# A change to a kernel

A Trainium2 kernel in Tile for eight cores. Each change is traced through the code before it is run; then its result is given, and at the end why.

## The inputs

From the reference program:

~~~python
D_MODEL = 1024
BATCH = 1
SEQ = 256
DEPTH = 1
HGRN_HEADS = 8
HGRN_DK = D_MODEL // HGRN_HEADS
HGRN_DV = D_MODEL // HGRN_HEADS
HGRN_CHUNK = 64
MOBA_HEADS = 8
MOBA_HD = D_MODEL // MOBA_HEADS
MOBA_BLOCK = 256
MOBA_TOPK = 3
MOBA_QCHUNK = 16
ROPE_THETA = 10000.0
D_FF = ((8 * D_MODEL + 3 * 256 - 1) // (3 * 256)) * 256
N_PROJ = 2 * HGRN_HEADS * HGRN_DK + 2 * HGRN_HEADS * HGRN_DV + 3 * MOBA_HEADS * MOBA_HD + 2 * D_MODEL
DN_ALPHA = (2.0 * DEPTH) ** 0.25
DN_BETA = (8.0 * DEPTH) ** -0.25
LN_EPS = 1e-5
RMS_EPS = 1e-6
kernel_name = 'hybrid_hgrn2_moba_deepnorm'
_drawn_inputs = setup_float32
def setup_float32(seed: int = 0) -> dict:
    key = jax.random.key(0)
    ks = jax.random.split(key, 16)
    def nrm(k, shape, scale):
        return jax.random.normal(k, shape, jnp.float32) * scale
    d_a = HGRN_HEADS * HGRN_DV
    d_b = MOBA_HEADS * MOBA_HD
    return {
        'x': nrm(ks[0], (BATCH, SEQ, D_MODEL), 1.0),
        'w_in': nrm(ks[1], (DEPTH, D_MODEL, N_PROJ), D_MODEL ** -0.5),
        'lb_logits': nrm(ks[2], (DEPTH + 1, HGRN_HEADS * HGRN_DK), 0.1),
        'hgrn_norm_w': 1.0 + nrm(ks[3], (DEPTH, d_a), 0.02),
        'w_branch_a': nrm(ks[4], (DEPTH, d_a, D_MODEL), d_a ** -0.5),
        'w_branch_b': nrm(ks[5], (DEPTH, d_b, D_MODEL), d_b ** -0.5),
        'b_gate': nrm(ks[6], (DEPTH, 2 * D_MODEL), 0.1),
        'w_out': nrm(ks[7], (DEPTH, D_MODEL, D_MODEL), D_MODEL ** -0.5 * DN_BETA),
        'ln1_w': 1.0 + nrm(ks[8], (DEPTH, D_MODEL), 0.02),
        'ln1_b': nrm(ks[9], (DEPTH, D_MODEL), 0.02),
        'w_ffn_in': nrm(ks[10], (DEPTH, D_MODEL, 2 * D_FF), D_MODEL ** -0.5),
        'w_ffn_down': nrm(ks[11], (DEPTH, D_FF, D_MODEL), D_FF ** -0.5 * DN_BETA),
        'ln2_w': 1.0 + nrm(ks[12], (DEPTH, D_MODEL), 0.02),
        'ln2_b': nrm(ks[13], (DEPTH, D_MODEL), 0.02),
    }
def setup_float32(seed=0):
    import zlib
    import numpy as np
    out = dict(_drawn_inputs(seed))
    spreads = {}
    factors = {'lb_logits': 8.0,
     'hgrn_norm_w': 24.97,
     'b_gate': 7.994,
     'ln1_w': 2.88,
     'ln1_b': 2.726,
     'ln2_w': 24.012,
     'ln2_b': 22.881,
     'w_branch_b': 3.19}
    for name, (base, spread) in spreads.items():
        noise = np.random.default_rng([zlib.crc32(name.encode()), seed]).standard_normal(out[name].shape)
        drawn = base * np.exp(spread * noise) if base else spread * noise
        out[name] = jnp.asarray(drawn.astype(out[name].dtype))
    for name, factor in factors.items():
        out[name] = (out[name] * factor).astype(out[name].dtype)
    return out
def setup_inputs():
    return {k: jnp.asarray(v).astype(jnp.bfloat16) for k, v in setup_float32(0).items()}
~~~

## The kernel

This version passes the check below.

~~~python
import numpy as np
import ml_dtypes
import concourse.bass as bass
import concourse.tile as tile
from concourse import mybir
from concourse.replica_groups import get_hbm_peer
BF = mybir.dt.bfloat16
F32 = mybir.dt.float32
A = mybir.AluOpType
AF = mybir.ActivationFunctionType
AX8 = ("core_a", "core_b", "hbm")
GROUP = [list(range(8))]
D = 1024
S = 256
NK = 8
FF = 2816
FC = FF // 8
ALPHA = 2.0 ** 0.25
LN_EPS = 1e-5
RMS_EPS = 1e-6
SCALE = 128 ** -0.5
LB_MIN = 5e-5
def input_shard_spec():
    return {
        "lb_logits": (None, AX8),
        "hgrn_norm_w": (None, AX8),
        "w_branch_a": (None, None, AX8),
        "w_branch_b": (None, None, AX8),
        "w_out": (None, None, AX8),
        "w_ffn_down": (None, AX8, None),
    }
def _rope_tables():
    half = 64
    inv = 10000.0 ** (-np.arange(half, dtype=np.float64) / half)
    ang = np.arange(S, dtype=np.float64)[None, :] * inv[:, None]
    c, s = np.cos(ang), np.sin(ang)
    t = np.concatenate([np.concatenate([c, c], 0), np.concatenate([-s, s], 0)], 1) * 128 ** -0.25
    return t.astype(ml_dtypes.bfloat16)
def _block_ones():
    i = np.arange(128) // 8
    return (i[:, None] == i[None, :]).astype(np.float32) / 1024
def kernel(tc: tile.TileContext, ins: dict, outs: list) -> None:
    nc = tc.nc
    V, SC, P, T, SY = nc.vector, nc.scalar, nc.gpsimd, nc.tensor, nc.sync
    out = outs[0]
    rope_d = nc.inline_tensor(_rope_tables(), name="rope_tab")
    bo_d = nc.inline_tensor(_block_ones(), name="blk_ones")
    with tc.sbuf_pool(name="sb", bufs=1) as sb, tc.psum_pool(name="ps", bufs=7) as pp, \
            tc.psum_pool(name="wp", bufs=1) as wpool:
        def tl(shape, dt, name):
            return sb.tile(shape, dt, name=name)
        def ps(name, dt=F32):
            n = 512 if dt == F32 else 1024
            return pp.tile([128, n], dt, name=name, tag="ps")
        xn = tl([128, 2, D], BF, "xn")
        xsrc = ins["x"][0].rearrange("(a p) d -> p a d", p=128)
        vrow = tl([32, 128], BF, "vrow")
        lrow = tl([2, 128], BF, "lrow")
        wz = tl([128, 512], BF, "wz")
        V.memset(vrow[:], 0.0)
        V.memset(wz[:], 0.0)
        SY.dma_start(out=lrow[:], in_=ins["lb_logits"][:, :])
        for a in range(2):
            SC.dma_start(out=xn[:, a, :], in_=xsrc[:, a, :])
        pid = SY.partition_id()
        wr = ins["w_in"][0].rearrange("(k p) n -> p k n", p=128)
        G_HQ, G_HF, G_HI, G_HG, G_MQ, G_MK, G_MV, G_GA, G_GB = range(9)
        wt = {}
        pair, odd = (pid >> 1).with_bounds(max_val=3), pid & 1
        def load_group(g):
            t = tl([128, NK, 128], BF, f"w{g}")
            SY.dma_start(out=t[:], in_=wr[:, :, bass.ds(pid * 128 + g * 1024, 128)])
            wt[g] = t
        def load_pair(g0, g1):
            t = tl([128, NK, 256], BF, f"w{g0}")
            SY.dma_start(out=t[:], in_=wr[:, :, bass.ds(pair * 256 + odd * ((g1 - g0) * 1024) + g0 * 1024, 256)])
            wt[g0] = t
        load_group(G_HF)
        load_group(G_HQ)
        rope = tl([128, 2, S], BF, "rope")
        load_pair(G_MQ, G_MK)
        load_pair(G_HI, G_MV)
        SY.dma_start(out=rope[:], in_=rope_d[:, :].rearrange("p (c t) -> p c t", c=2))
        load_group(G_HG)
        SY.dma_start(out=vrow[0:8, :], in_=ins["ln1_w"][0].rearrange("(r c) -> r c", c=128))
        SY.dma_start(out=vrow[8:16, :], in_=ins["ln1_b"][0].rearrange("(r c) -> r c", c=128))
        SY.dma_start(out=vrow[16:17, :], in_=ins["hgrn_norm_w"][:, :])
        SY.dma_start(out=vrow[17:19, :],
                     in_=ins["b_gate"][0, bass.ds(pair * 256 + odd * 1024, 256)].rearrange("(a n) -> a n", a=2))
        SY.dma_start(out=vrow[21:22, :], in_=ins["ln1_w"][:, bass.ds(pid * 128, 128)])
        load_pair(G_GA, G_GB)
        wb = {}
        def load_w(nm, gate):
            t = tl([128, NK, 128], BF, nm + "_t")
            if gate:
                gate(t[0:1, 0, 0:1])
            SY.dma_start(out=t[:], in_=ins[nm][0].rearrange("(p k) n -> p k n", k=NK))
            wb[nm] = t
        xown = tl([128, 2, 128], BF, "xown")
        def v_gate(ap):
            V.memset(ap, 0.0)
        def load_branch():
            load_w("w_branch_a", v_gate)
            load_w("w_branch_b", v_gate)
        def load_out():
            SC.activation(xown[0:1, 0, 0:1], wz[0:1, 0:1], AF.Copy)
            SY.dma_start(out=xown[:], in_=xsrc[:, :, bass.ds(pid * 128, 128)])
            load_w("w_out", None)
        wfi = tl([128, NK, 2, FC], BF, "wfi")
        wfd = tl([128, 3, D], BF, "wfd")
        bo = tl([128, 128], F32, "bo")
        lnv = tl([128, 4, 128], BF, "lnv")
        wfsrc = ins["w_ffn_in"][0].rearrange("(k p) n -> p k n", p=128)
        def load_wfi(k, n, gate=True):
            if gate:
                SC.activation(wfi[0:1, k:k + n, 0, 0:1], wz[0:1, 0:n].unsqueeze(2), AF.Copy)
            for i in range(k, k + n):
                SY.dma_start(out=wfi[:, i], in_=wfsrc[:, i, :].rearrange("p (j f) -> p j f", j=2)
                             [:, :, bass.ds(pid * FC, FC)])
        def load_wfd():
            V.memset(wfd[0:1, 0, 0:1], 0.0)
            SY.dma_start(out=wfd[:, 0:2, :], in_=ins["w_ffn_down"][0, 0:256].rearrange("(k p) n -> p k n", p=128))
            V.memset(wfd[0:1, 2, 0:1], 0.0)
            SY.dma_start(out=wfd[0:96, 2, :], in_=ins["w_ffn_down"][0, 256:352])
        def load_tail():
            V.memset(bo[0:1, 0:1], 0.0)
            SY.dma_start(out=bo[:], in_=bo_d[:, :])
            for i, nm in enumerate(("ln1_w", "ln1_b", "ln2_w", "ln2_b")):
                v = ins[nm][0].rearrange("(j c) -> j c", c=128)
                V.memset(lnv[0:1, i, 0:1], 0.0)
                SY.dma_start(out=lnv[:, i, :], in_=v.unsqueeze(0).broadcast_to([16, 8, 128]))
        ident = tl([128, 128], BF, "ident")
        P.memset(ident[:], 1.0)
        P.affine_select(out=ident[:], in_=ident[:], compare_op=A.is_equal, fill=0.0, base=0,
                        pattern=[[-1, 128]], channel_multiplier=1)
        mneg = tl([128, 128], BF, "mneg")
        P.memset(mneg[:], 0.0)
        P.affine_select(out=mneg[:], in_=mneg[:], compare_op=A.is_ge, fill=-30000.0, base=0,
                        pattern=[[-1, 128]], channel_multiplier=1)
        m01 = tl([128, 128], BF, "m01")
        P.memset(m01[:], 1.0)
        P.affine_select(out=m01[:], in_=m01[:], compare_op=A.is_ge, fill=0.0, base=0,
                        pattern=[[1, 128]], channel_multiplier=-1)
        zrow = wz[0:1, 0:128]
        cst = tl([128, 8], F32, "cst")
        P.memset(cst[:, 0:1], 0.0)
        P.memset(cst[:, 1:2], LN_EPS)
        P.memset(cst[:, 2:3], -0.5)
        P.memset(cst[:, 3:4], RMS_EPS)
        P.memset(cst[:, 4:5], 40.0)
        H = range(2)
        yaA = [tl([128, NK, 128], BF, f"yaA{h}") for h in H]
        ybA = [tl([128, NK, 128], BF, f"ybA{h}") for h in H]
        gA = [tl([128, NK, 128], BF, f"gA{h}") for h in H]
        rA = [tl([128, NK, 128], BF, f"rA{h}") for h in H]
        stA = [tl([128, NK, 2], F32, f"stA{h}") for h in H]
        rO = [tl([128, 128], BF, f"rO{h}") for h in H]
        pA = [tl([128, NK, 128], BF, f"pA{h}") for h in H]
        oA = [tl([128, D], BF, f"oA{h}") for h in H]
        QK, HV, GG = [tl([128, 2, S], BF, n) for n in ("QK", "HV", "GG")]
        shared = [t[:] for l in ((QK, HV, GG), yaA, ybA, gA, rA, stA, rO, pA, oA) for t in l]
        with tc.collective(replica_groups=GROUP, shared_outs=shared, sems=21) as cc:
            sems = list(cc.sems)
            def bcast(i, dst, src, **kw):
                inc = cc.remote_dma_broadcast_einops(dst, src, remote_sem=sems[i], **kw)
                cc.wait_inc(sems[i], inc, acquire=[dst])
            ET = mybir.EngineType
            def swap(i, dst, src):
                for arm in tc.SwitchCoreId([ET.Pool], n=128):
                    e = arm.logical % 2
                    peer = get_hbm_peer(arm.pa)
                    to = ((0x00ff, 1 - e, peer.peer_routing_id, peer.peer_pid),
                          (0xff00, e, arm.pa.rid, arm.pa.pnc))
                    cc.remote_dma_fused(
                        [bass.RemoteDMATransfer(
                            dma_engine_mask=m, srcs=[bass.Src(src[:, a, :])],
                            dsts=[bass.Dst(dst[:, e, :], rid=rid, pnc=pnc, write_sem=sems[i].sem)])
                            for m, a, rid, pnc in to], local_sem=sems[20])
                    cc.wait_inc(sems[20], 16, acquire_for_writing=[src[:]])
                cc.wait_inc(sems[i], 16, acquire=[dst[:]])
            man = tc.manual_schedule(engines={ET.PE, ET.Activation, ET.DVE, ET.Pool})
            man.__enter__()
            SC.preload_act_table_set("natural_log_exp_and_others")
            wps = wpool.tile([128, 512], F32, name="wps")
            def warm(n):
                for _ in range(n):
                    T.matmul(wps[:, 0:512], wz[:, 0:128], wz[:], start=True, stop=True)
            warm(6)
            xT = tl([128, NK, S], BF, "xT")
            for a in range(2):
                for q in range(2):
                    pt = ps(f"xt{a}{q}", BF)
                    for i in range(4):
                        k = 4 * q + i
                        T.transpose(pt[:, 128 * i:128 * (i + 1)], xn[:, a, 128 * k:128 * (k + 1)], ident[:])
                    dst = xT[:, 4 * q:4 * q + 4, 128 * a:128 * (a + 1)]
                    src = pt[:, 0:512].rearrange("p (k t) -> p k t", k=4)
                    if q == 0:
                        V.tensor_copy(dst, src)
                    else:
                        SC.activation(dst, src, AF.Copy)
            def projT(g, name, pair=False):
                p = ps(name)
                for a in range(2 if pair else 1):
                    for k in range(NK):
                        T.matmul(p[:, S * a:S * (a + 1)], wt[g][:, k, 128 * a:128 * (a + 1)], xT[:, k, :],
                                 start=(k == 0), stop=(k == NK - 1))
                return p
            def projN(g, name, n=128):
                p = ps(name)
                for h in H:
                    for k in range(NK):
                        T.matmul(p[:, n * h:n * (h + 1)], xT[:, k, 128 * h:128 * (h + 1)], wt[g][:, k, :],
                                 start=(k == 0), stop=(k == NK - 1))
                return p
            pl = ps("pl", BF)
            T.transpose(pl[:, 0:2], lrow[:], ident[0:2, 0:2])
            lcol = tl([128, 2], F32, "lcol")
            V.tensor_copy(lcol[:], pl[:, 0:2])
            lt = tl([128, 8], F32, "lt")
            LD, LE, LP, LB, LBF, L1M = [slice(i, i + 1) for i in range(6)]
            V.tensor_tensor(lt[:, LD], lcol[:, 1:2], lcol[:, 0:1], A.subtract)
            V.tensor_scalar(lt[:, LD], lt[:, LD], 40.0, -40.0, A.min, A.max)
            SC.activation(lt[:, LE], lt[:, LD], AF.Exp)
            SC.activation(lt[:, LP], lt[:, LE], AF.Ln, bias=1.0)
            SC.activation(lt[:, LB], lt[:, LP], AF.Exp, scale=-1.0)
            p_hf = projT(G_HF, "p_hf")
            zc = tl([128, S], F32, "zc")
            V.tensor_scalar(zc[:], p_hf[:, 0:S], -40.0, None, A.max)
            V.tensor_scalar(lt[:, LBF], lt[:, LB], LB_MIN, None, A.max)
            V.tensor_tensor(lt[:, L1M], lt[:, LD], lt[:, LP], A.subtract)
            Ez = tl([128, S], F32, "Ez")
            SC.activation(Ez[:], zc[:], AF.Exp, scale=-1.0)
            l2 = tl([128, S], F32, "l2")
            SC.activation(l2[:], Ez[:], AF.Ln, scale=lt[:, LBF], bias=1.0)
            l1 = tl([128, S], F32, "l1")
            SC.activation(l1[:], Ez[:], AF.Ln, bias=1.0)
            warm(2)
            p_hq = projT(G_HQ, "p_hq")
            warm(2)
            qc = tl([128, S], F32, "qc")
            V.tensor_scalar(qc[:], p_hq[:, 0:S], -40.0, None, A.max)
            Eq = tl([128, S], F32, "Eq")
            SC.activation(Eq[:], qc[:], AF.Exp, scale=-1.0)
            G = tl([128, S], F32, "G")
            V.tensor_tensor_scan(G[:], l2[:], l1[:], 0.0, A.add, A.subtract)
            w1 = tl([128, S], F32, "w1")
            P.tensor_tensor(w1[:], zc[:], l1[:], A.add)
            lq = tl([128, S], F32, "lq")
            SC.activation(lq[:], Eq[:], AF.Ln, bias=1.0)
            Gv = G[:].rearrange("p (b s) -> p b s", s=16)
            aC = tl([128, S], F32, "aC")
            aCv = aC[:].rearrange("p (b s) -> p b s", s=16)
            V.tensor_tensor(aCv, Gv, Gv[:, :, 7:8].broadcast_to([128, 16, 16]), A.subtract)
            Mc = Gv[:, :, 7]
            ca = tl([128, 56], F32, "ca")
            M2 = Mc.rearrange("p (m u) -> p m u", u=2)
            M4 = Mc.rearrange("p (m u) -> p m u", u=4)
            M8 = Mc.rearrange("p (m u) -> p m u", u=8)
            c4 = lambda o: ca[:, o:o + 8].rearrange("p (m u) -> p m u", u=2)
            c8 = lambda o: ca[:, o:o + 8].rearrange("p (m u) -> p m u", u=4)
            kg = tl([128, S], F32, "kg")
            V.tensor_tensor(kg[:], w1[:], aC[:], A.add)
            aq = tl([128, S], F32, "aq")
            V.tensor_tensor(aq[:], aC[:], lq[:], A.subtract)
            P.tensor_tensor(ca[:, 0:8], M2[:, :, 1], M2[:, :, 0], A.subtract)
            P.tensor_tensor(c8(32), M8[:, :, 4:8], M8[:, :, 3:4].broadcast_to([128, 2, 4]), A.subtract)
            P.tensor_tensor(ca[:, 40:48], Mc[:, 7:8].broadcast_to([128, 8]), Mc[:, 0:8], A.subtract)
            P.tensor_tensor(ca[:, 48:56], Mc[:, 8:16], Mc[:, 7:8].broadcast_to([128, 8]), A.subtract)
            V.tensor_tensor(c4(8), M4[:, :, 1:2].broadcast_to([128, 4, 2]), M4[:, :, 0:2], A.subtract)
            V.tensor_tensor(c4(16), M4[:, :, 2:4], M4[:, :, 1:2].broadcast_to([128, 4, 2]), A.subtract)
            V.tensor_tensor(c8(24), M8[:, :, 3:4].broadcast_to([128, 2, 4]), M8[:, :, 0:4], A.subtract)
            KC = tl([128, S], BF, "KC")
            SC.activation(KC[:], kg[:], AF.Exp, scale=-1.0, bias=lt[:, L1M])
            eq = tl([128, S], F32, "eq")
            SC.activation(eq[:], aq[:], AF.Exp)
            QC = tl([128, S], BF, "QC")
            V.tensor_tensor(QC[:], p_hq[:, 0:S], eq[:], A.mult)
            cf = tl([128, 56], F32, "cf")
            SC.activation(cf[:], ca[:], AF.Exp)
            qkr = tl([128, 2, S], BF, "qkr")
            p_qk = projT(G_MQ, "p_qk", True)
            for a in range(2):
                p = p_qk[:, S * a:S * (a + 1)]
                sw = tl([128, S], BF, f"qk_s{a}")
                SC.activation(sw[64:128, :], p[0:64, :], AF.Copy)
                SC.activation(sw[0:64, :], p[64:128, :], AF.Copy)
                t0, t1 = [tl([128, S], BF, f"qk_{i}{a}") for i in range(2)]
                V.tensor_tensor(t0[:], p, rope[:, 0, :], A.mult)
                V.tensor_tensor(t1[:], sw[:], rope[:, 1, :], A.mult)
                V.tensor_tensor(qkr[:, a, :], t0[:], t1[:], A.add)
            load_branch()
            def lvl(src, b, first, off, name, eng=V):
                n = 128 // b
                u = b // 16
                t = tl([128, n, u, 16], BF, name)
                sv = src[:].rearrange("p (m w u s) -> p m w u s", w=2, u=u, s=16)
                eng.tensor_tensor(t[:], sv[:, :, 0 if first else 1],
                                  cf[:, off:off + n * u].rearrange("p (m u) -> p m u", u=u)
                                  .unsqueeze(3).broadcast_to([128, n, u, 16]), A.mult)
                return t[:].rearrange("p m u s -> p (m u s)")
            K64 = lvl(KC, 64, True, 24, "K64", P)
            Q64 = lvl(QC, 64, False, 32, "Q64", P)
            K128 = lvl(KC, 128, True, 40, "K128", P)
            Q128 = lvl(QC, 128, False, 48, "Q128", P)
            swap(17, QK, qkr)
            qr, kr = QK[:, 0, :], QK[:, 1, :]
            KB = tl([128, 8, 2, 16], BF, "KB")
            KC2 = KC[:].rearrange("p (m u s) -> p m u s", u=2, s=16)
            V.tensor_tensor(KB[:, :, 0, :], KC2[:, :, 0, :],
                            cf[:, 0:8].unsqueeze(2).broadcast_to([128, 8, 16]), A.mult)
            V.tensor_copy(KB[:, :, 1, :], KC2[:, :, 1, :])
            K32 = lvl(KC, 32, True, 8, "K32")
            Q32 = lvl(QC, 32, False, 16, "Q32")
            KBf = KB[:].rearrange("p m u s -> p m (u s)")
            hvl = tl([128, 2, S], BF, "hvl")
            p_hv = projN(G_HI, "p_hv", 256)
            for h in H:
                SC.activation(hvl[:, :, 128 * h:128 * (h + 1)],
                              p_hv[:, S * h:S * (h + 1)].rearrange("p (a c) -> p a c", a=2), AF.Copy)
            swap(18, HV, hvl)
            load_out()
            hv, mv = [HV[:, j, :].rearrange("p (h c) -> p h c", h=2) for j in range(2)]
            def hgrn_scores(h):
                a_ps = ps(f"a{h}")
                T.matmul(a_ps[:, 0:128], zrow, zrow, start=True, stop=False)
                for b in range(4):
                    m = 4 * h + b
                    t0 = 128 * h + 32 * b
                    T.matmul(a_ps[32 * b:32 * b + 16, 32 * b:32 * b + 16], KC[:, t0:t0 + 16], QC[:, t0:t0 + 16],
                             start=False, stop=False)
                    T.matmul(a_ps[32 * b:32 * b + 32, 32 * b + 16:32 * b + 32], KBf[:, m, :],
                             QC[:, t0 + 16:t0 + 32], start=False, stop=False)
                for b in range(2):
                    o = 32 * (2 * h + b)
                    T.matmul(a_ps[64 * b:64 * b + 32, 64 * b + 32:64 * b + 64], K32[:, o:o + 32], Q32[:, o:o + 32],
                             start=False, stop=False)
                T.matmul(a_ps[0:64, 64:128], K64[:, 64 * h:64 * h + 64], Q64[:, 64 * h:64 * h + 64],
                         start=False, stop=False)
                T.matmul(a_ps[:, 0:128], zrow, zrow, start=False, stop=True)
                return a_ps
            def hgrn_mask(h, a_ps):
                aT = tl([128, 128], BF, f"aT{h}")
                V.tensor_tensor(aT[:], a_ps[:, 0:128], m01[:], A.mult)
                return aT
            def hgrn_o(h, aT, aT2):
                o_ps = ps(f"o{h}")
                if h:
                    T.matmul(o_ps[:, 0:128], aT2[:], hv[:, 0, :], start=True, stop=False)
                T.matmul(o_ps[:, 0:128], aT[:], hv[:, h, :], start=(h == 0), stop=True)
                st = tl([128, 4], F32, f"rst{h}")
                sq = tl([128, 128], BF, f"rsq{h}")
                SC.activation(sq[:], o_ps[:, 0:128], AF.Square, scale=128 ** -0.5, accum_out=st[:, 0:1])
                SC.activation(st[:, 2:3], st[:, 0:1], AF.Ln, bias=cst[:, 3:4])
                SC.activation(st[:, 1:2], st[:, 2:3], AF.Exp, scale=-0.5)
                return o_ps, st
            def hgrn_y(h, o_ps, st):
                y = tl([128, 128], BF, f"ya{h}")
                V.scalar_tensor_tensor(y[:], o_ps[:, 0:128], st[:, 1:2], hgs[:, 128 * h:128 * (h + 1)],
                                       A.mult, A.mult)
                return y
            def hgrn_send(h, y):
                yt = ps(f"yt{h}", BF)
                T.transpose(yt[:, 0:128], y[:], ident[:])
                yT = tl([128, 128], BF, f"yaT{h}")
                V.tensor_scalar(yT[:], yt[:, 0:128], vcol[:, 16:17], None, A.mult)
                bcast(2 * h + 1, yaA[h][:], yT[:], repeat="R (a k) t -> S (R a) k t", sizes=dict(k=8))
            def att_scores(h):
                n = 128 * (h + 1)
                s_ps = ps(f"s{h}")
                T.matmul(s_ps[:, 0:n], qr[:, 128 * h:128 * (h + 1)], kr[:, 0:n], start=True, stop=False)
                T.matmul(s_ps[:, n - 128:n], ident[:], mneg[:], start=False, stop=True)
                return s_ps
            def att_exp(h, s_ps):
                n = 128 * (h + 1)
                sm = tl([128, 4], F32, f"sm{h}")
                V.reduce_max(sm[:, 0:1], s_ps[:, 0:n], axis=mybir.AxisListType.X, negate=True)
                pr = tl([128, n], BF, f"pr{h}")
                SC.activation(pr[:], s_ps[:, 0:n], AF.Exp, bias=sm[:, 0:1], accum_out=sm[:, 2:3])
                return pr, sm
            def att_norm(h, pr, sm):
                n = 128 * (h + 1)
                V.reciprocal(sm[:, 3:4], sm[:, 2:3])
                pn = tl([128, n], BF, f"pn{h}")
                V.tensor_scalar(pn[:], pr[:], sm[:, 3:4], None, A.mult)
                return pn
            def att_tr(h, pn):
                n = 128 * (h + 1)
                pt = ps(f"pt{h}", BF)
                for j in range(h + 1):
                    T.transpose(pt[:, 128 * j:128 * (j + 1)], pn[:, 128 * j:128 * (j + 1)], ident[:])
                pT = tl([128, n], BF, f"pT{h}")
                V.tensor_copy(pT[:], pt[:, 0:n])
                return pT
            def att_out(h, pT):
                y_ps = ps(f"yb{h}")
                for j in range(h + 1):
                    T.matmul(y_ps[:, 0:128], mv[:, j, :], pT[:, 128 * j:128 * (j + 1)],
                             start=(j == 0), stop=(j == h))
                yT = tl([128, 128], BF, f"ybT{h}")
                SC.activation(yT[:], y_ps[:, 0:128], AF.Copy)
                bcast(2 * h, ybA[h][:], yT[:], repeat="R (a k) t -> S (R a) k t", sizes=dict(k=8))
            a0 = hgrn_scores(0)
            aT0 = hgrn_mask(0, a0)
            s0 = att_scores(0)
            s1 = att_scores(1)
            a1 = hgrn_scores(1)
            a2 = ps("a2")
            T.matmul(a2[:, 0:128], K128, Q128, start=True, stop=True)
            e0 = att_exp(0, s0)
            e1 = att_exp(1, s1)
            p_hg = projN(G_HG, "p_hg")
            hge = tl([128, S], F32, "hge")
            hc = tl([128, S], F32, "hgc")
            V.tensor_scalar(hc[:], p_hg[:, 0:S], -40.0, None, A.max)
            SC.activation(hge[:], hc[:], AF.Exp, scale=-1.0)
            aT1 = hgrn_mask(1, a1)
            aT2 = tl([128, 128], BF, "aT2")
            V.tensor_copy(aT2[:], a2[:, 0:128])
            pn0 = att_norm(0, *e0)
            o0 = hgrn_o(0, aT0, None)
            pn1 = att_norm(1, *e1)
            pT0 = att_tr(0, pn0)
            o1 = hgrn_o(1, aT1, aT2)
            hl = tl([128, S], F32, "hgl")
            SC.activation(hl[:], hge[:], AF.Ln, bias=1.0)
            hg = tl([128, S], F32, "hgg")
            SC.activation(hg[:], hl[:], AF.Exp, scale=-1.0)
            hgs = tl([128, S], F32, "hgs")
            V.tensor_tensor(hgs[:], p_hg[:, 0:S], hg[:], A.mult)
            pv = ps("pv", BF)
            T.transpose(pv[:, 0:32], vrow[:], ident[0:32, 0:32])
            vcol = tl([128, 32], F32, "vcol")
            V.tensor_copy(vcol[:], pv[:, 0:32])
            vcb = tl([128, 32], BF, "vcb")
            P.tensor_copy(vcb[:], vcol[:])
            y0 = hgrn_y(0, *o0)
            pT1 = att_tr(1, pn1)
            hgrn_send(0, y0)
            att_out(0, pT0)
            att_out(1, pT1)
            y1 = hgrn_y(1, *o1)
            hgrn_send(1, y1)
            load_wfi(0, 5)
            p_g = projT(G_GA, "p_g", True)
            ggl = tl([128, 2, S], BF, "ggl")
            gc, ge = [tl([128, 2, S], F32, n) for n in ("gc", "ge")]
            for a in range(2):
                V.tensor_scalar(gc[:, a, :], p_g[:, S * a:S * (a + 1)], vcol[:, 17 + a:18 + a], -40.0, A.add, A.max)
                SC.activation(ge[:, a, :], gc[:, a, :], AF.Exp, scale=-1.0)
            SC.activation(ge[:], ge[:], AF.Ln, bias=1.0)
            SC.activation(ggl[:], ge[:], AF.Exp, scale=-1.0)
            swap(19, GG, ggl)
            SC.preload_act_table_set("silu_and_others")
            def merge(h):
                ts = slice(128 * h, 128 * (h + 1))
                m = []
                for j, (w, y) in enumerate(((wb["w_branch_a"], yaA[h]), (wb["w_branch_b"], ybA[h]))):
                    z = ps(f"z{j}{h}")
                    for k in range(NK):
                        T.matmul(z[:, 0:128], w[:, k, :], y[:, k, :], start=(k == 0), stop=(k == NK - 1))
                    t = tl([128, 128], BF, f"m{j}{h}")
                    V.tensor_tensor(t[:], z[:, 0:128], GG[:, j, ts], A.mult)
                    m.append(t)
                g = tl([128, 128], BF, f"g{h}")
                V.tensor_tensor(g[:], m[0][:], m[1][:], A.add)
                bcast(4 + h, gA[h][:], g[:], repeat="R (a k) t -> S (R a) k t", sizes=dict(k=8))
            xoa = tl([128, 2, 128], F32, "xoa")
            xoT = tl([128, S], F32, "xoT")
            def residual():
                SC.activation(xoa[:], xown[:], AF.Copy, scale=ALPHA)
                pxo = ps("pxo", BF)
                for a in range(2):
                    T.transpose(pxo[:, 128 * a:128 * (a + 1)], xown[:, a, :], ident[:])
                V.tensor_scalar(xoT[:], pxo[:, 0:S], vcol[:, 21:22], ALPHA, A.mult, A.mult)
            wo = wb["w_out"]
            psts = {}
            def mix_T(h):
                ts = slice(128 * h, 128 * (h + 1))
                rp = ps(f"rp{h}")
                for k in range(NK):
                    T.matmul(rp[:, 0:128], wo[:, k, :], gA[h][:, k, :], start=(k == 0), stop=(k == NK - 1))
                rT = tl([128, 128], BF, f"rT{h}")
                V.scalar_tensor_tensor(rT[:], rp[:, 0:128], vcol[:, 21:22], xoT[:, ts], A.mult, A.add)
                bcast(6 + h, rA[h][:], rT[:], repeat="R p t -> S p R t")
            def mix_N(h):
                rn = ps(f"rn{h}")
                for k in range(NK):
                    T.matmul(rn[:, 0:128], gA[h][:, k, :], wo[:, k, :], start=(k == 0), stop=(k == NK - 1))
                st = tl([128, 2], F32, f"pst{h}")
                rN = tl([128, 128], BF, f"rN{h}")
                V.scalar_tensor_tensor(rN[:], rn[:, 0:128], 1.0, xoa[:, h, :], A.mult, A.add,
                                       accum_out=st[:, 0:1])
                sq = tl([128, 128], BF, f"rnsq{h}")
                SC.activation(sq[:], rN[:], AF.Square, accum_out=st[:, 1:2])
                bcast(8 + h, stA[h][:], st[:], repeat="R p f -> S p R f")
                bcast(10 + h, rO[h][:], rN[:], rearrange="R (S p) c -> S (p R) c")
            cd = tl([2, 2, FC], BF, "cd")
            pcd = [ps(f"pc{j}") for j in range(2)]
            def cd_part(k0, k1):
                for k in range(k0, k1):
                    for j in range(2):
                        T.matmul(pcd[j][0:2, 0:FC], vcb[:, k:k + 9:8], wfi[:, k, j, :],
                                 start=(k == 0), stop=(k == NK - 1))
            def ln_stats(m, ex2, o, act=False):
                V.scalar_tensor_tensor(o[:, 0:1], m, -1.0, m, A.mult, A.mult)
                V.scalar_tensor_tensor(o[:, 1:2], ex2, o[:, 0:1], cst[:, 1:2], A.add, A.max)
                if act:
                    SC.activation(o[:, 3:4], o[:, 1:2], AF.Ln)
                    SC.activation(o[:, 2:3], o[:, 3:4], AF.Exp, scale=-0.5)
                else:
                    P.tensor_tensor(o[:, 2:3], o[:, 1:2], cst[:, 2:3], A.pow)
            def ffn_stats(h):
                stt = tl([128, 2], F32, f"stt{h}")
                V.tensor_reduce(stt[:], stA[h][:].rearrange("p r f -> p f r"), axis=mybir.AxisListType.X, op=A.add)
                V.scalar_tensor_tensor(stt[:], stt[:], 1.0 / D, cst[:, 0:2], A.mult, A.add)
                o = tl([128, 8], F32, f"ln1{h}")
                ln_stats(stt[:, 0:1], stt[:, 1:2], o)
                ms = tl([128, 2], BF, f"ms{h}")
                V.tensor_scalar(ms[:, 0:1], stt[:, 0:1], -1.0, None, A.mult)
                return o, ms
            def ms0f(ms, o):
                V.tensor_tensor(ms[:, 1:2], o[:, 1:2], o[:, 2:3], A.mult)
            def ffn_mm(h, k0, k1, hp=None):
                hp = hp or [ps(f"h{j}{h}") for j in range(2)]
                for k in range(k0, k1):
                    for j in range(2):
                        T.matmul(hp[j][:, 0:FC], rA[h][:, k, :], wfi[:, k, j, :], start=(k == 0), stop=False)
                return hp
            def ffn_mt(h, ms):
                mp = ps(f"mp{h}", BF)
                T.transpose(mp[0:2, 0:128], ms[:], ident[:])
                mt = tl([2, 128], BF, f"mt{h}")
                V.tensor_copy(mt[:], mp[0:2, 0:128])
                return mt
            def ffn_corr(hp, mt):
                for j in range(2):
                    T.matmul(hp[j][:, 0:FC], mt[:], cd[:, j, :], start=False, stop=True)
            def ffn_silu(h, hp, o):
                s = tl([128, FC], BF, f"fs{h}")
                SC.activation(s[:], hp[0][:, 0:FC], AF.Silu, scale=o[:, 2:3])
                return s
            def ffn_mul(h, hp, o, s):
                act = tl([128, FC], BF, f"act{h}")
                V.scalar_tensor_tensor(act[:], hp[1][:, 0:FC], o[:, 2:3], s[:], A.mult, A.mult)
                return act
            def ffn_act(h, hp, o):
                return ffn_mul(h, hp, o, ffn_silu(h, hp, o))
            def ffn_tr(h, act, dve=False):
                at = ps(f"at{h}", BF)
                T.transpose(at[:, 0:128], act[:, 0:128], ident[:])
                T.transpose(at[:, 128:256], act[:, 128:256], ident[:])
                T.transpose(at[0:96, 256:384], act[:, 256:352], ident[:])
                aT = tl([128, 3, 128], BF, f"actT{h}")
                V.tensor_copy(aT[:, 0:2, :], at[:, 0:256].rearrange("p (f t) -> p f t", f=2))
                if dve:
                    V.tensor_copy(aT[0:96, 2, :], at[0:96, 256:384])
                else:
                    SC.activation(aT[0:96, 2, :], at[0:96, 256:384], AF.Copy)
                return aT
            def ffn_down(h, aT, n):
                dp = ps(f"dp{n}{h}")
                for f in range(3):
                    kk = 128 if f < 2 else 96
                    T.matmul(dp[:, 0:512], aT[0:kk, f, :], wfd[0:kk, f, :].rearrange("p (j n c) -> p n j c", n=2, c=128)[:, n],
                             start=(f == 0), stop=(f == 2))
                return dp
            parts = [tl([128, 2, 512], BF, f"part{h}") for h in H]
            def part_copy(h, n, dp):
                part = parts[h]
                if h == 0:
                    dst = part[:].rearrange("p a b -> p (a b)").rearrange("p (j n c) -> p n j c", n=2, c=128)[:, n]
                    src = dp[:, 0:512].rearrange("p (j c) -> p j c", c=128)
                if h == 0 and n == 0:
                    V.tensor_copy(dst, src)
                elif h == 0:
                    SC.activation(dst, src, AF.Copy)
                else:
                    V.tensor_copy(part[:, n, 0:224], dp[:, 0:224])
                    SC.activation(part[:, n, 224:512], dp[:, 224:512], AF.Copy)
                if h == 0 and n:
                    bcast(12, pA[0][:], part[:].rearrange("p a b -> p (a b)"), rearrange="R (S p) (j c) -> S (p j) R c",
                          sizes=dict(j=8))
                elif h:
                    bcast(13 + 3 * n, pA[1][n::2], part[:, n, :], rearrange="R (S p) (j c) -> S (p j) R c",
                          sizes=dict(j=4))
            def own_a(h):
                st = tl([128, 2], F32, f"ost{h}")
                cp = tl([128, 128], BF, f"ocp{h}")
                V.tensor_scalar(cp[:], rO[h][:], 1.0, 0.0, A.mult, A.add, accum_out=st[:, 0:1])
                SC.activation(cp[:], rO[h][:], AF.Square, accum_out=st[:, 1:2])
                return st
            def own_b(h, st):
                bp = ps(f"bp{h}")
                T.matmul(bp[:, 0:2], bo[:], st[:], start=True, stop=True)
                o = tl([128, 8], F32, f"oln{h}")
                V.tensor_tensor(o[:, 4:6], bp[:, 0:2], cst[:, 0:2], A.add)
                ln_stats(o[:, 4:5], o[:, 5:6], o)
                t = tl([128, 128], F32, f"x1n{h}")
                V.scalar_tensor_tensor(t[:], rO[h][:], o[:, 4:5], lnv[:, 0, :], A.subtract, A.mult)
                return t, o
            def own_c(h, t, o):
                V.scalar_tensor_tensor(t[:], t[:], o[:, 2:3], lnv[:, 1, :], A.mult, A.add)
                return t
            def final_sum(h, x1):
                yp = ps(f"yp{h}")
                for r in range(NK):
                    T.matmul(yp[:, 0:128], ident[:], pA[h][:, r, :], start=(r == 0), stop=(r == NK - 1))
                z = tl([128, 128], F32, f"z2{h}")
                st = tl([128, 2], F32, f"fst{h}")
                V.scalar_tensor_tensor(z[:], x1[:], ALPHA, yp[:, 0:128], A.mult, A.add, accum_out=st[:, 0:1])
                sq = tl([128, 128], BF, f"fsq{h}")
                SC.activation(sq[:], z[:], AF.Square, accum_out=st[:, 1:2])
                return z, st
            def final_ln(h, z, st):
                bp = ps(f"bp2{h}")
                T.matmul(bp[:, 0:2], bo[:], st[:], start=True, stop=True)
                o = tl([128, 8], F32, f"fln{h}")
                V.tensor_scalar(o[:, 0:1], bp[:, 0:1], bp[:, 0:1], -1.0, A.mult, A.mult)
                V.scalar_tensor_tensor(o[:, 1:2], bp[:, 1:2], o[:, 0:1], cst[:, 0:1], A.add, A.max)
                SC.activation(o[:, 3:4], o[:, 1:2], AF.Ln, bias=cst[:, 1:2])
                SC.activation(o[:, 2:3], o[:, 3:4], AF.Exp, scale=-0.5)
                t = tl([128, 128], F32, f"fo{h}")
                V.scalar_tensor_tensor(t[:], z[:], bp[:, 0:1], lnv[:, 2, :], A.subtract, A.mult)
                ob = tl([128, 128], BF, f"fob{h}")
                V.scalar_tensor_tensor(ob[:], t[:], o[:, 2:3], lnv[:, 3, :], A.mult, A.add)
                bcast(14 + h, oA[h][:], ob[:], repeat="R (p j) c -> S (R p) (j c)", sizes=dict(j=8))
                SY.dma_start(out=out[0, 128 * h:128 * (h + 1), :], in_=oA[h][:])
            merge(0)
            load_wfi(5, 2)
            residual()
            merge(1)
            load_wfi(7, 1)
            cd_part(0, 3)
            mix_T(0)
            mix_N(0)
            cd_part(3, 5)
            mix_T(1)
            mix_N(1)
            load_wfd()
            load_tail()
            cd_part(5, 6)
            o0, ms0 = ffn_stats(0)
            hp0 = ffn_mm(0, 0, 6)
            ms0f(ms0, o0)
            mt0 = ffn_mt(0, ms0)
            ffn_mm(0, 6, 8, hp0)
            cd_part(6, 8)
            SC.activation(cd[:, 0, :], pcd[0][0:2, 0:FC], AF.Copy)
            V.tensor_copy(cd[:, 1, :], pcd[1][0:2, 0:FC])
            x0a = own_a(0)
            o1, ms1 = ffn_stats(1)
            x1a = own_a(1)
            hp1 = ffn_mm(1, 0, 2)
            ffn_corr(hp0, mt0)
            s0 = ffn_silu(0, hp0, o0)
            ms0f(ms1, o1)
            ffn_mm(1, 2, 3, hp1)
            mt1 = ffn_mt(1, ms1)
            act0 = ffn_mul(0, hp0, o0, s0)
            x0b = own_b(0, x0a)
            ffn_mm(1, 3, 4, hp1)
            x1b = own_b(1, x1a)
            ffn_mm(1, 4, 6, hp1)
            aT0 = ffn_tr(0, act0)
            x1_0 = own_c(0, *x0b)
            x1_1 = own_c(1, *x1b)
            ffn_mm(1, 6, 8, hp1)
            ffn_corr(hp1, mt1)
            s1 = ffn_silu(1, hp1, o1)
            SC.preload_act_table_set("natural_log_exp_and_others")
            dn0 = ffn_down(0, aT0, 0)
            act1 = ffn_mul(1, hp1, o1, s1)
            warm(1)
            aT1 = ffn_tr(1, act1, True)
            dn0b = ffn_down(0, aT0, 1)
            part_copy(0, 0, dn0)
            part_copy(0, 1, dn0b)
            dn1 = ffn_down(1, aT1, 0)
            part_copy(1, 0, dn1)
            dn1b = ffn_down(1, aT1, 1)
            part_copy(1, 1, dn1b)
            z0 = final_sum(0, x1_0)
            final_ln(0, *z0)
            z1 = final_sum(1, x1_1)
            final_ln(1, *z1)
            man.__exit__(None, None, None)
~~~

## The check

Each version is built for the chip and then run in the instruction-level simulator with its race detector on. The run must end, and the outputs must be finite and agree with the reference within bounds. A version can fail by a data race, a semaphore race, a deadlock, NaN or inf, wrong values, a read of memory that it has not written, or a refusal by the build. The simulator fills memory that was never written with NaN and refuses most reads of bytes that still belong to an earlier tile. Tile gives a tile its slot at its first write; tiles of one tag take their slots in the order in which the code first writes them, while other ready work may be reordered; a deadlock over slots is found when the kernel is built.

## Change 1, to the kernel above

~~~diff
--- before.py
+++ after.py
@@ -105,7 +105,7 @@
         def load_out():
             SC.activation(xown[0:1, 0, 0:1], wz[0:1, 0:1], AF.Copy)
             SY.dma_start(out=xown[:], in_=xsrc[:, :, bass.ds(pid * 128, 128)])
-            load_w("w_out", None)
+            load_w("w_out", lambda ap: SC.activation(ap, wz[0:1, 0:1], AF.Copy))
         wfi = tl([128, NK, 2, FC], BF, "wfi")
         wfd = tl([128, 3, D], BF, "wfd")
         bo = tl([128, 128], F32, "bo")
@@ -270,25 +270,39 @@
             V.tensor_tensor(c4(8), M4[:, :, 1:2].broadcast_to([128, 4, 2]), M4[:, :, 0:2], A.subtract)
             V.tensor_tensor(c4(16), M4[:, :, 2:4], M4[:, :, 1:2].broadcast_to([128, 4, 2]), A.subtract)
             V.tensor_tensor(c8(24), M8[:, :, 3:4].broadcast_to([128, 2, 4]), M8[:, :, 0:4], A.subtract)
+            qkr = tl([128, 2, S], BF, "qkr")
+            p_qk = projT(G_MQ, "p_qk", True)
+            sw = tl([128, 2, S], BF, "sw")
+            t0, t1 = [tl([128, 2, S], BF, f"qk_{i}") for i in range(2)]
+            def rope_swap(a):
+                p = p_qk[:, S * a:S * (a + 1)]
+                SC.activation(sw[64:128, a, :], p[0:64, :], AF.Copy)
+                SC.activation(sw[0:64, a, :], p[64:128, :], AF.Copy)
+            def rope_t0(a):
+                V.tensor_tensor(t0[:, a, :], p_qk[:, S * a:S * (a + 1)], rope[:, 0, :], A.mult)
+            def rope_t1(a):
+                V.tensor_tensor(t1[:, a, :], sw[:, a, :], rope[:, 1, :], A.mult)
+            def rope_add(a):
+                V.tensor_tensor(qkr[:, a, :], t0[:, a, :], t1[:, a, :], A.add)
+            rope_swap(0)
             KC = tl([128, S], BF, "KC")
             SC.activation(KC[:], kg[:], AF.Exp, scale=-1.0, bias=lt[:, L1M])
             eq = tl([128, S], F32, "eq")
             SC.activation(eq[:], aq[:], AF.Exp)
+            rope_t0(0)
             QC = tl([128, S], BF, "QC")
             V.tensor_tensor(QC[:], p_hq[:, 0:S], eq[:], A.mult)
             cf = tl([128, 56], F32, "cf")
             SC.activation(cf[:], ca[:], AF.Exp)
-            qkr = tl([128, 2, S], BF, "qkr")
-            p_qk = projT(G_MQ, "p_qk", True)
-            for a in range(2):
-                p = p_qk[:, S * a:S * (a + 1)]
-                sw = tl([128, S], BF, f"qk_s{a}")
-                SC.activation(sw[64:128, :], p[0:64, :], AF.Copy)
-                SC.activation(sw[0:64, :], p[64:128, :], AF.Copy)
-                t0, t1 = [tl([128, S], BF, f"qk_{i}{a}") for i in range(2)]
-                V.tensor_tensor(t0[:], p, rope[:, 0, :], A.mult)
-                V.tensor_tensor(t1[:], sw[:], rope[:, 1, :], A.mult)
-                V.tensor_tensor(qkr[:, a, :], t0[:], t1[:], A.add)
+            rope_swap(1)
+            rope_t1(0)
+            rope_t0(1)
+            rope_add(0)
+            rope_t1(1)
+            KB = tl([128, 8, 2, 16], BF, "KB")
+            KC2 = KC[:].rearrange("p (m u s) -> p m u s", u=2, s=16)
+            V.tensor_copy(KB[:, :, 1, :], KC2[:, :, 1, :])
+            rope_add(1)
             load_branch()
             def lvl(src, b, first, off, name, eng=V):
                 n = 128 // b
@@ -305,11 +319,8 @@
             Q128 = lvl(QC, 128, False, 48, "Q128", P)
             swap(17, QK, qkr)
             qr, kr = QK[:, 0, :], QK[:, 1, :]
-            KB = tl([128, 8, 2, 16], BF, "KB")
-            KC2 = KC[:].rearrange("p (m u s) -> p m u s", u=2, s=16)
             V.tensor_tensor(KB[:, :, 0, :], KC2[:, :, 0, :],
                             cf[:, 0:8].unsqueeze(2).broadcast_to([128, 8, 16]), A.mult)
-            V.tensor_copy(KB[:, :, 1, :], KC2[:, :, 1, :])
             K32 = lvl(KC, 32, True, 8, "K32")
             Q32 = lvl(QC, 32, False, 16, "Q32")
             KBf = KB[:].rearrange("p m u s -> p m (u s)")
@@ -320,6 +331,7 @@
                               p_hv[:, S * h:S * (h + 1)].rearrange("p (a c) -> p a c", a=2), AF.Copy)
             swap(18, HV, hvl)
             load_out()
+            load_wfi(0, 5)
             hv, mv = [HV[:, j, :].rearrange("p (h c) -> p h c", h=2) for j in range(2)]
             def hgrn_scores(h):
                 a_ps = ps(f"a{h}")
@@ -343,17 +355,19 @@
                 aT = tl([128, 128], BF, f"aT{h}")
                 V.tensor_tensor(aT[:], a_ps[:, 0:128], m01[:], A.mult)
                 return aT
-            def hgrn_o(h, aT, aT2):
+            def hgrn_mm(h, aT, aT2):
                 o_ps = ps(f"o{h}")
                 if h:
                     T.matmul(o_ps[:, 0:128], aT2[:], hv[:, 0, :], start=True, stop=False)
                 T.matmul(o_ps[:, 0:128], aT[:], hv[:, h, :], start=(h == 0), stop=True)
+                return o_ps
+            def hgrn_rms(h, o_ps):
                 st = tl([128, 4], F32, f"rst{h}")
                 sq = tl([128, 128], BF, f"rsq{h}")
                 SC.activation(sq[:], o_ps[:, 0:128], AF.Square, scale=128 ** -0.5, accum_out=st[:, 0:1])
                 SC.activation(st[:, 2:3], st[:, 0:1], AF.Ln, bias=cst[:, 3:4])
                 SC.activation(st[:, 1:2], st[:, 2:3], AF.Exp, scale=-0.5)
-                return o_ps, st
+                return st
             def hgrn_y(h, o_ps, st):
                 y = tl([128, 128], BF, f"ya{h}")
                 V.scalar_tensor_tensor(y[:], o_ps[:, 0:128], st[:, 1:2], hgs[:, 128 * h:128 * (h + 1)],
@@ -400,49 +414,54 @@
                 yT = tl([128, 128], BF, f"ybT{h}")
                 SC.activation(yT[:], y_ps[:, 0:128], AF.Copy)
                 bcast(2 * h, ybA[h][:], yT[:], repeat="R (a k) t -> S (R a) k t", sizes=dict(k=8))
+            p_hg = projN(G_HG, "p_hg")
+            hgt = [tl([128, S], F32, f"hg{i}") for i in range(4)]
+            SC.activation(hgt[0][:], p_hg[:, 0:S], AF.Relu, bias=cst[:, 4:5])
+            SC.activation(hgt[1][:], hgt[0][:], AF.Exp, scale=-1.0, bias=cst[:, 4:5])
             a0 = hgrn_scores(0)
             aT0 = hgrn_mask(0, a0)
             s0 = att_scores(0)
             s1 = att_scores(1)
+            pv = ps("pv", BF)
+            T.transpose(pv[:, 0:32], vrow[:], ident[0:32, 0:32])
             a1 = hgrn_scores(1)
             a2 = ps("a2")
             T.matmul(a2[:, 0:128], K128, Q128, start=True, stop=True)
+            o0 = hgrn_mm(0, aT0, None)
             e0 = att_exp(0, s0)
             e1 = att_exp(1, s1)
-            p_hg = projN(G_HG, "p_hg")
-            hge = tl([128, S], F32, "hge")
-            hc = tl([128, S], F32, "hgc")
-            V.tensor_scalar(hc[:], p_hg[:, 0:S], -40.0, None, A.max)
-            SC.activation(hge[:], hc[:], AF.Exp, scale=-1.0)
-            aT1 = hgrn_mask(1, a1)
-            aT2 = tl([128, 128], BF, "aT2")
-            V.tensor_copy(aT2[:], a2[:, 0:128])
-            pn0 = att_norm(0, *e0)
-            o0 = hgrn_o(0, aT0, None)
-            pn1 = att_norm(1, *e1)
-            pT0 = att_tr(0, pn0)
-            o1 = hgrn_o(1, aT1, aT2)
-            hl = tl([128, S], F32, "hgl")
-            SC.activation(hl[:], hge[:], AF.Ln, bias=1.0)
-            hg = tl([128, S], F32, "hgg")
-            SC.activation(hg[:], hl[:], AF.Exp, scale=-1.0)
-            hgs = tl([128, S], F32, "hgs")
-            V.tensor_tensor(hgs[:], p_hg[:, 0:S], hg[:], A.mult)
-            pv = ps("pv", BF)
-            T.transpose(pv[:, 0:32], vrow[:], ident[0:32, 0:32])
+            P.tensor_scalar(hgt[2][:], hgt[1][:], 1.0, None, A.add)
+            hgs = hgt[3]
             vcol = tl([128, 32], F32, "vcol")
             V.tensor_copy(vcol[:], pv[:, 0:32])
             vcb = tl([128, 32], BF, "vcb")
             P.tensor_copy(vcb[:], vcol[:])
-            y0 = hgrn_y(0, *o0)
+            aT1 = hgrn_mask(1, a1)
+            pn0 = att_norm(0, *e0)
+            V.reciprocal(hgt[2][:], hgt[2][:])
+            P.tensor_tensor(hgs[:], p_hg[:, 0:S], hgt[2][:], A.mult)
+            aT2 = tl([128, 128], BF, "aT2")
+            V.tensor_copy(aT2[:], a2[:, 0:128])
+            r0 = hgrn_rms(0, o0)
+            pT0 = att_tr(0, pn0)
+            o1 = hgrn_mm(1, aT1, aT2)
+            pn1 = att_norm(1, *e1)
             pT1 = att_tr(1, pn1)
+            att_out(0, pT0)
+            p_g = ps("p_g")
+            def gate_mm(a):
+                for k in range(NK):
+                    T.matmul(p_g[:, S * a:S * (a + 1)], wt[G_GA][:, k, 128 * a:128 * (a + 1)], xT[:, k, :],
+                             start=(k == 0), stop=(k == NK - 1))
+            r1 = hgrn_rms(1, o1)
+            y0 = hgrn_y(0, o0, r0)
+            att_out(1, pT1)
             hgrn_send(0, y0)
-            att_out(0, pT0)
-            att_out(1, pT1)
-            y1 = hgrn_y(1, *o1)
+            y1 = hgrn_y(1, o1, r1)
+            gate_mm(0)
             hgrn_send(1, y1)
-            load_wfi(0, 5)
-            p_g = projT(G_GA, "p_g", True)
+            gate_mm(1)
+            load_wfi(5, 3)
             ggl = tl([128, 2, S], BF, "ggl")
             gc, ge = [tl([128, 2, S], F32, n) for n in ("gc", "ge")]
             for a in range(2):
@@ -627,10 +646,8 @@
                 bcast(14 + h, oA[h][:], ob[:], repeat="R (p j) c -> S (R p) (j c)", sizes=dict(j=8))
                 SY.dma_start(out=out[0, 128 * h:128 * (h + 1), :], in_=oA[h][:])
             merge(0)
-            load_wfi(5, 2)
             residual()
             merge(1)
-            load_wfi(7, 1)
             cd_part(0, 3)
             mix_T(0)
             mix_N(0)
~~~

### Trace

1. Inventory, in diff order.
   - `load_out`: `w_out` gains an ACT gate write on its tile.
   - Rope block: moved ahead of `KC`; `sw`, `t0`, `t1` become `[128, 2, S]` tiles. `KB` half 1 is copied earlier.
   - `KB` half 0 stays after `swap(17, ...)`.
   - `load_wfi(0, 5)` moves up, behind `load_out()`.
   - `hgrn_o` is split into `hgrn_mm` and `hgrn_rms`.
   - Middle section: `p_hg` first, gate via `Relu`, tiles `hg0`..`hg3`, a Pool add, a DVE reciprocal, a Pool multiply with `p_hg`; `pv` earlier; `p_g` filled by `gate_mm`; `load_wfi(5, 3)`.
   - Tail: the later `load_wfi(5, 2)` and `load_wfi(7, 1)` removed.

2. `load_w("w_out", lambda ap: SC.activation(ap, wz[0:1, 0:1], AF.Copy))`. The gate receives `t[0:1, 0, 0:1]`, shape [1, 1], and `wz` is memset at the top. The DMA then overwrites the whole tile, a write after write that Tile tracks on that tile. Operand shapes agree. Closed.

3. Rope. Is any half read before it is written? `rope_swap(0)` writes `sw[:, 0, :]` in two 64-partition pieces, `rope_t0(0)` writes `t0[:, 0, :]`, then come `rope_swap(1)`, `rope_t1(0)` reading `sw[:, 0]`, `rope_t0(1)`, `rope_add(0)`, `rope_t1(1)`, `rope_add(1)`. For a=0 and a=1 every source has its writer earlier in the code, and `qkr` is complete before `swap(17, QK, qkr)`. The closures read `t0`, `t1` at kernel scope; the `t0 = 128 * h + 32 * b` inside `hgrn_scores` is local to that function, so it does not rebind them. `V.tensor_tensor` in `rope_t0` has one PSUM input (`p_qk`) and one SBUF input, within the limit of one PSUM tensor for VectorE.

4. `KB`. Half 1 is `KC2[:, :, 1, :]` after `KC` was written by the ACT `Exp`. Half 0 needs `cf`, also written before. `KBf` is built after both. All 32 columns of each block are filled.

5. `load_wfi`. Trips k=0..4 now go at the first call and k=5..7 at `load_wfi(5, 3)`; the gate `wz[0:1, 0:n].unsqueeze(2)` has n=5 then n=3, against `wfi[0:1, k:k + n, 0, 0:1]`, shape [1, n, 1] on both sides. All eight k are loaded once before `cd_part(0, 3)`. The removed calls leave no k missing.

6. The gate arithmetic. `hg0 = relu(p_hg + 40)` with `cst[:, 4:5]` set by `P.memset(cst[:, 4:5], 40.0)`. `hg1 = exp(-hg0 + 40)` = exp(-max(p_hg, -40)). `hg2 = 1 + hg1`, inverted in place on DVE, gives the sigmoid. The product with `p_hg` equals the old `hgs`. exp(40) is about 2.4e17, finite in F32. Values hold.

7. The engines and memories of those steps. ACT reads `p_hg` from PSUM: allowed. `P.tensor_scalar(hgt[2][:], hgt[1][:], 1.0, None, A.add)` has both operands from `tl`, thus SBUF. The reciprocal is DVE on SBUF. Next: `P.tensor_tensor(hgs[:], p_hg[:, 0:S], hgt[2][:], A.mult)`. `P` is `nc.gpsimd`. What memory is `p_hg`? It is `projN(G_HG, "p_hg")`, which returns `p = ps(name)`, and `ps` calls `pp.tile(...)` where `pp` is `tc.psum_pool(name="ps", bufs=7)`. The first input is therefore a PSUM operand on GpSimd.

8. Is that legal anywhere? The Trainium skill's page "PSUM — Partial Sum Buffer" states that GpSimd can neither read nor write PSUM, and that an operation of this engine with a PSUM operand fails the back end's verifier. The engine is named explicitly as `P`, not `nc.any`, so nothing reroutes it. The earlier version did this product with `V.tensor_tensor(hgs[:], p_hg[:, 0:S], hg[:], A.mult)`, where DVE may read PSUM. Every other Pool call in the printed code, such as `P.tensor_tensor(w1[:], zc[:], l1[:], A.add)` and `P.tensor_copy(vcb[:], vcol[:])`, takes SBUF tiles. The instruction is emitted unconditionally, once, so the refusal does not depend on a schedule.

9. Could the seven `ps` slots deadlock at the build instead? First writes after `p_hv`: `p_hg`, `a0`, `s0`, `s1`, `pv`, `a1`, `a2`, `o0`. When `o0` is written, `a0` has had its only reader `hgrn_mask(0, a0)` placed earlier, so the live set is `p_hg`, `s0`, `s1`, `pv`, `a1`, `a2`, `o0`: seven of seven. PE waits only for the mask and for `p_hv`'s copies, which need nothing from later PE work.
   - Next, `pt0` needs a slot: `s0` and `s1` are released by `att_exp`, placed before it. `o1` follows with `pv`, `a1`, `a2` released by their copies.
   - Then `pt1`, `yb0`, `yb1`, `yt0`, `p_g`, `yt1`: `pt0` and `pt1` die at their copies, `yb0` and `yb1` at theirs, `o0` at `y0`, `o1` at `y1`. The live count stays under seven. No cycle appears.

10. Split of `hgrn_o`. `o0 = hgrn_mm(0, aT0, None)` starts with `aT0` and `start=(h == 0)`; `hgrn_mm(1, ...)` starts with `aT2` and ends with `aT1`, both written by DVE earlier. `hgrn_y(0, o0, r0)` gets `st` from `hgrn_rms`, and `hgs` is assigned before. `p_g` is filled by two complete groups, a=0 then a=1, each closing before the next starts, with `hgrn_send(1, y1)`'s transpose in another tile. The sends use the same `sems` indices 0 to 3, each still once. `vcol` is written before `hgrn_send(0, y0)`.

11. Weighing. Rope, `KB`, the weight loads, the slot count and the arithmetic close. One fault remains and is certain: the Pool multiply whose input `p_hg` lies in PSUM. It would be met when the kernel is built, before any simulated wait, value or race could matter. The forecast is a refusal by the build at `P.tensor_tensor(hgs[:], p_hg[:, 0:S], hgt[2][:], A.mult)`.

Verdict before the run: the build refuses it (chance of passing: 2 in 100).

### Result

The version was refused by the build.

~~~text
ValueError: I-969 (InstTensorTensor): ins[0], tensor 'p_hg_885', is in PSUM, which the Pool engine (nc.gpsimd) cannot read or write, and the compiler refuses it. Issue this instruction on nc.vector or nc.scalar, or give it a tensor in SBUF
~~~

## Trying a fix

Steps 7 and 8 found it: the message's `InstTensorTensor` on the Pool engine, with `ins[0]` the PSUM tensor `p_hg_885`, is the product into `hgs` that the change moved to `P`. DVE may read PSUM and already computes the reciprocal just before; no other printed Pool call takes a `ps` tile.

~~~diff
--- before.py
+++ after.py
@@ -440,5 +440,5 @@
             pn0 = att_norm(0, *e0)
             V.reciprocal(hgt[2][:], hgt[2][:])
-            P.tensor_tensor(hgs[:], p_hg[:, 0:S], hgt[2][:], A.mult)
+            V.tensor_tensor(hgs[:], p_hg[:, 0:S], hgt[2][:], A.mult)
             aT2 = tl([128, 128], BF, "aT2")
             V.tensor_copy(aT2[:], a2[:, 0:128])
~~~

DVE takes one PSUM input, `p_hg`, and one SBUF input, so the refusal goes. The product stands behind the reciprocal and before both `hgrn_y` calls, and needs only earlier work, so no wait turns back on itself. The seven `ps` slots just suffice at `o0`, and `p_hg` is still released before `pt0`. The refusal may have hidden a fault in the moved loads or sends, but none appears in the code. Chance of passing: 89 in 100.

The patched version passed the check.

The run confirms that this product was what the build refused, and that the rest of the change passes the check with it on `V`; the patched version was not run on a chip. The patch cures the fault, since no Pool instruction reads PSUM any more. It gives up the part of the change that took this multiply off DVE. Copying `p_hg` to SBUF on ACT first would have kept it on Pool, at the price of one more instruction.

## Why change 1 failed

The deciding rule is that GpSimd can neither read nor write PSUM. The Trainium skill's PSUM page states it. `P` names that engine outright, so nothing moves the instruction elsewhere. Before the change the product ran on the Vector engine, which may read PSUM and takes at most one tensor input from it; `p_hg` was the only one.

On a chip. The build refuses this version, so no program exists and nothing reaches a chip.

The trace in hindsight. Step 7 decided it by following `p_hg` through `projN` and `ps` to the PSUM pool, and step 8 supplied the rule.

One statement is false, and two more are inexact. Step 9 says "PE waits only for the mask and for `p_hv`'s copies". In the code `s0` and `s1` also wait for `QK` from `swap(17, QK, qkr)`, `a2` for `K128` and `Q128` from Pool, and `pv` for the loads into `vrow`. Step 9 also says that `a1` is released by a copy; its only reader is the multiply in `hgrn_mask(1, a1)`. Step 1 says that the rope block moved ahead of `KC`; only its projection and `rope_swap(0)` did, and its other steps are interleaved after `KC`. None of the three touches the forecast. The count of seven live slots at `o0` recounts correctly: `p_hg`, `s0`, `s1`, `pv`, `a1`, `a2`, `o0`.

The refusal by itself left steps 2 to 6, 9 and 10 untested. The patched version keeps the lines they treat, except for the engine of the product into `hgs`, and its pass supports them in the simulator.

To carry over. When a change puts an operation on `nc.gpsimd`, trace each operand, the output included, back to the pool that made it, and check that none is a PSUM tile, such as a matmul result not yet copied to SBUF.
